# A change to a kernel

A Trainium2 kernel in Tile for eight cores. Each change is traced through the code before it is run; then its result is given, and at the end why.

## The inputs

From the reference program:

~~~python
D_MODEL = 1024
BATCH = 1
SEQ = 512
DEPTH = 1
CHUNK = 64
D_MIX = D_MODEL
HG_HEADS = 4
HG_DK = 128
HG_DV = 128
HG_WIDTH = HG_HEADS * HG_DV
AT_HEADS = 8
AT_DH = 64
AT_WIDTH = AT_HEADS * AT_DH
Q_RANK = 256
KV_RANK = 128
IDX_HEADS = 4
IDX_DH = 64
TOPK_MAX = 256
IN_SIZES = (
    HG_HEADS * HG_DK,
    HG_HEADS * HG_DK,
    HG_HEADS * HG_DV,
    HG_HEADS * HG_DV,
    Q_RANK,
    KV_RANK,
    IDX_DH,
    IDX_HEADS,
)
D_IN = sum(IN_SIZES)
IN_SPLITS = tuple(int(v) for v in np.cumsum(IN_SIZES)[:-1])
N_EXPERTS = 64
TOP_K = 8
N_GROUPS = 8
TOPK_GROUPS = 4
D_EXPERT = 256
D_SHARED = 256
ROUTED_SCALE = 2.5
ALPHA = (2.0 * DEPTH) ** 0.25
BETA = (8.0 * DEPTH) ** -0.25
LN_EPS = 1e-5
RMS_EPS = 1e-6
kernel_name = "hybrid_hgrn2_dsa_moe_deepnorm"
_drawn_inputs = setup_float32
def setup_float32(seed: int = 0) -> dict:
    key = jax.random.key(0)
    ks = jax.random.split(key, 32)
    f32 = jnp.float32
    L = DEPTH
    def nrm(k, shape, s):
        return jax.random.normal(k, shape, f32) * s
    return {
        "x": jax.random.normal(ks[0], (BATCH, SEQ, D_MODEL), f32),
        "w_in": nrm(ks[1], (L, D_MODEL, D_IN), D_MODEL ** -0.5),
        "hg_lb_logits": nrm(ks[2], (DEPTH + 1, HG_HEADS * HG_DK), 0.1),
        "hg_norm_g": 1.0 + nrm(ks[3], (L, HG_DV), 0.02),
        "q_norm_g": 1.0 + nrm(ks[4], (L, Q_RANK), 0.02),
        "w_q_up": nrm(ks[5], (L, Q_RANK, AT_WIDTH), Q_RANK ** -0.5),
        "w_qidx_up": nrm(ks[6], (L, Q_RANK, IDX_HEADS * IDX_DH), Q_RANK ** -0.5),
        "kv_norm_g": 1.0 + nrm(ks[7], (L, KV_RANK), 0.02),
        "w_kv_up": nrm(ks[8], (L, KV_RANK, 2 * AT_WIDTH), KV_RANK ** -0.5),
        "idx_ln_g": 1.0 + nrm(ks[9], (L, IDX_DH), 0.02),
        "idx_ln_b": nrm(ks[10], (L, IDX_DH), 0.02),
        "w_out": nrm(ks[11], (L, D_MIX, D_MODEL), BETA * D_MIX ** -0.5),
        "ln1_g": 1.0 + nrm(ks[12], (L, D_MODEL), 0.02),
        "ln1_b": nrm(ks[13], (L, D_MODEL), 0.02),
        "w_router": nrm(ks[14], (L, D_MODEL, N_EXPERTS), D_MODEL ** -0.5),
        "router_bias": nrm(ks[15], (L, N_EXPERTS), 0.01),
        "w_e_gate": nrm(ks[16], (L, N_EXPERTS, D_MODEL, D_EXPERT), D_MODEL ** -0.5),
        "w_e_up": nrm(ks[17], (L, N_EXPERTS, D_MODEL, D_EXPERT), D_MODEL ** -0.5),
        "w_e_down": nrm(ks[18], (L, N_EXPERTS, D_EXPERT, D_MODEL), BETA * D_EXPERT ** -0.5),
        "w_s_gate": nrm(ks[19], (L, D_MODEL, D_SHARED), D_MODEL ** -0.5),
        "w_s_up": nrm(ks[20], (L, D_MODEL, D_SHARED), D_MODEL ** -0.5),
        "w_s_down": nrm(ks[21], (L, D_SHARED, D_MODEL), BETA * D_SHARED ** -0.5),
        "ln2_g": 1.0 + nrm(ks[22], (L, D_MODEL), 0.02),
        "ln2_b": nrm(ks[23], (L, D_MODEL), 0.02),
    }
def setup_float32(seed=0):
    import zlib
    import numpy as np
    out = dict(_drawn_inputs(seed))
    spreads = {}
    factors = {'hg_lb_logits': 6.32,
     'hg_norm_g': 3.286,
     'kv_norm_g': 3.865,
     'ln2_g': 2.827,
     'ln2_b': 2.91}
    for name, (base, spread) in spreads.items():
        noise = np.random.default_rng([zlib.crc32(name.encode()), seed]).standard_normal(out[name].shape)
        drawn = base * np.exp(spread * noise) if base else spread * noise
        out[name] = __import__('jax').numpy.asarray(drawn.astype(out[name].dtype))
    for name, factor in factors.items():
        out[name] = (out[name] * factor).astype(out[name].dtype)
    return out
def setup_inputs():
    return {k: jnp.asarray(v).astype(jnp.bfloat16) for k, v in setup_float32(0).items()}
~~~

## The kernel

This version passes the check below. Parts that the changes do not touch are left out, as marked.

~~~python
# ... lines 1 to 3 stand in the diff
A = mybir.AluOpType
AF = mybir.ActivationFunctionType
AX = mybir.AxisListType
F32, BF, F16, U32, I32, U8 = dt.float32, dt.bfloat16, dt.float16, dt.uint32, dt.int32, dt.uint8
GROUPS = [list(range(8))]
ALPHA = 2.0 ** 0.25
# ... lines 10 to 16 stand in the diff
def input_shard_spec():
    e = ("core_a", "core_b", "hbm")
    return {
        "w_e_gate": (None, e, None, None),
# ... lines 21 to 23 left out
def kernel(tc, ins, outs):
    nc = tc.nc
    V, S, G, T, SP = nc.vector, nc.scalar, nc.gpsimd, nc.tensor, nc.sync
    out = outs[0]
    x = ins["x"]
    w_in = ins["w_in"]
    def dbg(name, ap):
# ... lines 31 to 37 stand in the diff
        ctx.enter_context(nc.allow_non_contiguous_dma(reason="small parameter loads"))
        ctx.enter_context(nc.allow_low_precision("fp16 activations"))
        pool = ctx.enter_context(tc.sbuf_pool(name="sb", bufs=1))
        ring = ctx.enter_context(tc.sbuf_pool(name="ring", bufs=2))
        psp = ctx.enter_context(tc.psum_pool(name="ps", bufs=8))
        dram = ctx.enter_context(tc.tile_pool(name="dr", bufs=1, space=bass.MemoryType.DRAM))
        def ps(shape, dtype=F32, name="pt", tag="b"):
            return psp.tile(shape, dtype, tag=tag, name=name, bufs=6 if tag == "b" else 1)
# ... lines 46 to 58 stand in the diff
                ALIAS[n] = tg
        def sb(shape, dtype, name):
            if DBG is not None and name not in SZ:
                import math
                SZ[name] = math.prod(shape[1:]) * dt.size(dtype)
            return pool.tile(shape, dtype, name=name, tag=ALIAS.get(name, name))
        S.preload_act_table_set("natural_log_exp_and_others")
        xT = sb([128, 8, 512], BF, "xT")
        w_dsa = sb([128, 8, 452], BF, "w_dsa")
        S.dma_start(out=w_dsa[:], in_=w_in[0, :, 2048:2500].rearrange("(k p) c -> p k c", p=128))
        for j in range(4):
            SP.dma_start_transpose(out=xT[:, :, j * 128:(j + 1) * 128], in_=x[0, j * 128:(j + 1) * 128, :])
# ... lines 71 to 73 left out
        def colslice(c0, n):
            return w_in[0][:, bass.ds(c0, n)].rearrange("(k p) c -> p k c", p=128)
        qng = sb([128, 2], BF, "qng")
        S.dma_start(out=qng[:], in_=ins["q_norm_g"][0].rearrange("(k p) -> p k", p=128))
        ilng = sb([128, 2, 64], BF, "ilng")
        S.dma_start(out=ilng[:, 0, :], in_=ins["idx_ln_g"][0].partition_broadcast(128))
        S.dma_start(out=ilng[:, 1, :], in_=ins["idx_ln_b"][0].partition_broadcast(128))
        w_qidx = sb([128, 2, 256], BF, "w_qidx")
        SP.dma_start(out=w_qidx[:], in_=ins["w_qidx_up"][0].rearrange("(k p) c -> p k c", p=128))
        SP.dma_start(out=w_f[:], in_=colslice(512 + head * 128, 128))
        kvng = sb([128, 1], BF, "kvng")
        SP.dma_start(out=kvng[:], in_=ins["kv_norm_g"][0].rearrange("(p o) -> p o", o=1))
        lbl = sb([128, 2], BF, "lbl")
        SP.dma_start(out=lbl[:], in_=ins["hg_lb_logits"][:, bass.ds(head * 128, 128)].rearrange("l p -> p l"))
        w_kv = sb([128, 1024], BF, "w_kv")
        SP.dma_start(out=w_kv[:], in_=ins["w_kv_up"][0])
        SP.dma_start(out=w_v[:], in_=colslice(1024 + pid * 64, 64))
# ... lines 91 to 121 stand in the diff
            wd.append(t_[:, 2, :])
        def load_expert(e, parts=(0, 1, 2)):
# ... lines 124 to 131 stand in the diff
        def warm(n, dep=None):
# ... lines 133 to 139 stand in the diff
        id16 = sb([128, 128], F16, "id16")
        G.tensor_copy(id16[:], ident[:])
        idbf = sb([128, 128], BF, "idbf")
        G.tensor_copy(idbf[:], ident[:])
# ... lines 144 to 146 left out
        G.tensor_copy(swp[:, 0:64], ident[:, 64:128])
        G.tensor_copy(swp[:, 64:128], ident[:, 0:64])
        dup = sb([128, 2, 128], F32, "dup")
        G.memset(dup[:], 0.0)
        for h in range(2):
            for a in range(2):
                G.tensor_copy(dup[64 * h:64 * h + 64, h, 64 * a:64 * a + 64], ident[64 * h:64 * h + 64, 64 * h:64 * h + 64])
        dupb = sb([128, 2, 128], BF, "dupb")
        G.tensor_copy(dupb[:], dup[:])
# ... lines 156 to 161 stand in the diff
        cmask = sb([128, 128], F32, "cmask")
        G.memset(cmask[:], 1.0)
        G.affine_select(out=cmask[:], in_=cmask[:], compare_op=A.is_ge, fill=0.0, base=0, pattern=[[1, 128]], channel_multiplier=-1)
        G.memset(cmask[0:64, 64:128], 0.0)
# ... lines 166 to 172 left out
        G.iota(tab[:], pattern=[[64, 8]], base=0, channel_multiplier=0, allow_small_or_imprecise_dtypes=True)
        p64 = sb([128, 1], F32, "p64")
        V.tensor_copy(p64[:], tab[:, bass.ds(pid, 1)])
        keyi = sb([128, 256], F32, "keyi")
        G.iota(keyi[0:64, :], pattern=[[1, 256]], base=0, channel_multiplier=0, allow_small_or_imprecise_dtypes=True)
        G.iota(keyi[64:128, :], pattern=[[1, 256]], base=256, channel_multiplier=0, allow_small_or_imprecise_dtypes=True)
        qcol = sb([128, 1], F32, "qcol")
        G.iota(qcol[0:64, :], pattern=[[0, 1]], base=0, channel_multiplier=1, allow_small_or_imprecise_dtypes=True)
        G.iota(qcol[64:128, :], pattern=[[0, 1]], base=0, channel_multiplier=1, allow_small_or_imprecise_dtypes=True)
        qpos = sb([128, 1], F32, "qpos")
        V.tensor_tensor(out=qpos[:], in0=qcol[:], in1=p64[:], op=A.add)
        V.tensor_scalar(out=qpos[:], in0=qpos[:], scalar1=-1.0, scalar2=0.0, op0=A.mult, op1=A.add)
        dist = sb([128, 256], F16, "dist")
        S.activation(out=dist[:], in_=keyi[:], func=AF.Abs, bias=qpos[:, 0:1])
        cm = sb([128, 256], F32, "cm")
        V.tensor_scalar(out=cm[:], in0=keyi[:], scalar1=p64[:, 0:1], scalar2=64.0, op0=A.subtract, op1=A.is_ge)
        V.tensor_scalar(out=cm[:], in0=cm[:], scalar1=NEG, scalar2=0.0, op0=A.mult, op1=A.add)
        V.scalar_tensor_tensor(out=cm[:], in0=keyi[:], scalar=-1e-30, in1=cm[:], op0=A.mult, op1=A.add)
        salibi = sb([128, 2, 4, 128], F16, "salibi")
        for p in range(4):
            for a in range(2):
                sl = 2.0 ** (-(2 * p + a + 1))
                V.tensor_scalar(out=salibi[:, :, p, 64 * a:64 * a + 64], in0=dup[:, :, 64 * a:64 * a + 64], scalar1=sl, scalar2=0.0, op0=A.mult, op1=A.add)
        qbd = sb([128, 4, 128], F16, "qbd")
# ... lines 197 to 218 stand in the diff
        S.activation(out=ld[:, 1:2], in_=ld[:, 1:2], func=AF.Ln, bias=1.0)
        S.activation(out=ld[:, 1:2], in_=ld[:, 1:2], func=AF.Exp, scale=-1.0)
        S.activation(out=ld[:, 2:3], in_=ld[:, 0:1], func=AF.Exp, scale=-1.0)
        S.activation(out=ld[:, 2:3], in_=ld[:, 2:3], func=AF.Ln, bias=1.0)
        V.tensor_scalar(out=ld[:, 2:3], in0=ld[:, 2:3], scalar1=-1.0, scalar2=0.0, op0=A.mult, op1=A.add)
        lb = ld[:, 1:2]
        ln1mlb = ld[:, 2:3]
        wkv16 = sb([128, 1024], F16, "wkv16")
        kvg32 = sb([128, 1], F32, "kvg32")
        V.tensor_copy(kvg32[:], kvng[:])
        V.tensor_scalar(out=wkv16[:], in0=w_kv[:], scalar1=kvg32[:, 0:1], scalar2=0.0, op0=A.mult, op1=A.add)
        qg32 = sb([128, 2], F32, "qg32")
        V.tensor_copy(qg32[:], qng[:])
        xoT = sb([128, 8, 128], BF, "xoT")
        for a in range(2):
            V.tensor_copy(xoT[:, :, 64 * a:64 * a + 64], xT[:, :, bass.ds(pid * 64, 64)])
        kn = sb([128, 4, 128], F16, "kn")
        cn = sb([128, 4, 128], F16, "cn")
        kst = sb([128, 4, 6], F32, "kst")
        kmv = sb([128, 4, 2], F32, "kmv")
        css = sb([128, 4], F32, "css")
        krs = sb([128, 4], F32, "krs")
        crs = sb([128, 4], F32, "crs")
# ... lines 242 to 253 stand in the diff
                T.matmul(pcq[:, m, :], lhsT=w_dsa[:, k, m * 128:(m + 1) * 128], rhs=xoT[:, k, 0:64], start=(k == 0), stop=(k == 7))
# ... lines 255 to 260 stand in the diff
        for m in range(2):
            T.matmul(pss[:], lhsT=ones[:], rhs=csq[:, m, :], start=(m == 0), stop=(m == 1))
        pf = ps([128, 512], name="pf")
        for k in range(8):
            T.matmul(pf[:], lhsT=w_f[:, k, :], rhs=xT[:, k, :], start=(k == 0), stop=(k == 7))
        qrs = sb([128, 64], F32, "qrs")
        S.activation(out=qrs[:], in_=pss[:], func=AF.Ln, scale=1.0 / 256, bias=eps_rms[:])
        S.activation(out=qrs[:], in_=qrs[:], func=AF.Exp, scale=-0.5)
# ... lines 269 to 273 left out
        S.activation(out=krs[:], in_=kmv[:, :, 1], func=AF.Ln, bias=eps_ln[:])
        S.activation(out=krs[:], in_=krs[:], func=AF.Exp, scale=-0.5)
        cqf = sb([128, 2, 64], F32, "cqf")
        for m in range(2):
            V.scalar_tensor_tensor(out=cqf[:, m, :], in0=pcq[:, m, :], scalar=qg32[:, m:m + 1], in1=qrs[:], op0=A.mult, op1=A.mult)
        cqh = sb([128, 2, 64], F16, "cqh")
        cql = sb([128, 2, 64], F16, "cql")
        S.copy(cqh[:], cqf[:])
        for j in range(4):
            src = pk[j // 2][:, j % 2, 128:192]
            V.tensor_scalar(out=kf[:, j, :], in0=src, scalar1=kmv[:, j, 0:1], scalar2=krs[:, j:j + 1], op0=A.subtract, op1=A.mult)
        V.tensor_tensor(out=cql[:], in0=cqf[:], in1=cqh[:], op=A.subtract)
        V.tensor_tensor(out=kf[:], in0=kf[:], in1=ilng[:, 0:1, :].to_broadcast([128, 4, 64]), op=A.mult)
        V.tensor_tensor(out=kf[:], in0=kf[:], in1=ilng[:, 1:2, :].to_broadcast([128, 4, 64]), op=A.add)
        S.copy(kn[:, :, 0:64], kf[:])
# ... lines 289 to 297 stand in the diff
            for k in range(2):
                for c in (cqh, cql):
                    T.matmul(pqi[:, h, :], lhsT=wqid[:, k, h, :, :].rearrange("p a c -> p (a c)"), rhs=c[:, k, :], start=(n == 0), stop=(n == 3))
                    n += 1
        qih = sb([128, 4, 64], F16, "qih")
        qil = sb([128, 4, 64], F16, "qil")
        S.copy(qih[:], pqi[:])
        V.tensor_tensor(out=qil[:], in0=pqi[:], in1=qih[:], op=A.subtract)
        kkT = sb([128, 512], F16, "kkT")
        pkt = ps([128, 512], F16, name="pkt")
        for j in range(4):
            T.transpose(pkt[:, j * 128:(j + 1) * 128], kn[:, j, :], id16[:])
        S.copy(kkT[:], pkt[:])
        xc = sb([128, 512], F32, "xc")
        V.tensor_scalar(out=xc[:], in0=pf[:], scalar1=-80.0, scalar2=0.0, op0=A.max, op1=A.add)
        rl = sb([128, 4, 256], F32, "rl")
        for p in range(2):
# ... lines 315 to 319 left out
            S.activation(out=rl[:, 2 * p:2 * p + 2, :], in_=pl[:], func=AF.Relu)
        scr = sb([128, 256], F32, "scr")
        acc_ = cm
        for h in range(4):
            dst = scr if h == 3 else sb([128, 256], F32, "wk" if h % 2 == 0 else "scr1")
            V.scalar_tensor_tensor(out=dst[:], in0=rl[:, h, :], scalar=widx[:, h:h + 1], in1=acc_[:], op0=A.mult, op1=A.add)
            acc_ = dst
        wk = sb([128, 256], F32, "wk")
        srt = sb([128, 16, 8], F32, "srt")
# ... lines 329 to 331 left out
        bcs = sb([128, 512], F32, "bcs")
        eq = sb([128, 512], F32, "eq")
        kinv = sb([128, 512], BF, "kinv")
        qdec = sb([128, 512], BF, "qdec")
# ... lines 336 to 349 stand in the diff
            S.activation(out=l1[:], in_=ef[:], func=AF.Ln, bias=1.0)
            S.activation(out=l2[:], in_=ef[:], func=AF.Ln, bias=1.0, scale=lb)
            G.tensor_tensor(out=l2[:], in0=l2[:], in1=l1[:], op=A.subtract)
            G.tensor_tensor(out=xc[:], in0=xc[:], in1=l1[:], op=A.add)
            pqh = H["pqh"] = ps([128, 512], name="pqh")
            for k in range(8):
                T.matmul(pqh[:], lhsT=w_q[:, k, :], rhs=xT[:, k, :], start=(k == 0), stop=(k == 7))
            pv = H["pv"] = ps([128, 4, 64], name="pv")
            for j in range(4):
                for k in range(8):
                    T.matmul(pv[:, j, :], lhsT=xT[:, k, j * 128:(j + 1) * 128], rhs=w_v[:, k, :], start=(k == 0), stop=(k == 7))
            for j in range(4):
                S.activation(out=junk[:], in_=pk[j // 2][:, j % 2, 0:128], func=AF.Square, accum_out=css[:, j:j + 1])
            S.activation(out=crs[:], in_=css[:], func=AF.Ln, scale=1.0 / 128, bias=eps_rms[:])
            S.activation(out=crs[:], in_=crs[:], func=AF.Exp, scale=-0.5)
            for j in range(4):
                S.activation(out=cn[:, j, :], in_=pk[j // 2][:, j % 2, 0:128], func=AF.Copy, scale=crs[:, j:j + 1])
        def b1():
# ... lines 368 to 372 left out
        def b2():
            S.activation(out=eq[:], in_=H["pqh"][:], func=AF.Exp, scale=-1.0)
            S.activation(out=eq[:], in_=eq[:], func=AF.Ln, bias=1.0)
            for p in range(2):
                t_ = ps([128, 512], name="pkk")
                T.matmul(t_[:], lhsT=wkv16[:, p * 128:(p + 1) * 128], rhs=ckT[:], start=True, stop=True)
                S.copy(kT[:, p, :], t_[:])
        def b3():
# ... lines 381 to 383 left out
            for p in range(2, 4):
                t_ = ps([128, 512], name="pkk")
                T.matmul(t_[:], lhsT=wkv16[:, p * 128:(p + 1) * 128], rhs=ckT[:], start=True, stop=True)
                S.copy(kT[:, p, :], t_[:])
        def b4():
# ... lines 389 to 395 left out
        def b6():
# ... lines 397 to 401 left out
            for j in range(2):
                t_ = ps([128, 512], name="pvv")
                T.matmul(t_[:], lhsT=ckT[:, j * 128:(j + 1) * 128], rhs=wkv16[:, 512:1024], start=True, stop=True)
                S.copy(va[:, j, :], t_[:])
        def b7():
# ... lines 407 to 411 left out
        def bt(c):
            S.activation(out=st[:, c, :], in_=H["ts"][:], func=AF.Copy, scale=plast[:, c - 1:c])
            if c < 7:
                nt = ring.tile([128, 64], F32, name="nt")
                V.scalar_tensor_tensor(out=nt[:], in0=H["ts"][:], scalar=plast[:, c - 1:c], in1=H["pg"][c % 2][:, c // 2, :], op0=A.mult, op1=A.add)
                H["ts"] = nt
        def bcp():
            V.copy_predicated(sc16[:], cmask8[:], H["psx"][:])
        def bva():
            for j in range(2, 4):
                t_ = ps([128, 512], name="pvv")
                T.matmul(t_[:], lhsT=ckT[:, j * 128:(j + 1) * 128], rhs=wkv16[:, 512:1024], start=True, stop=True)
                S.copy(va[:, j, :], t_[:])
            pq = ps([128, 4, 64], name="pq")
            for p in range(4):
                for k in range(2):
                    T.matmul(pq[:, p, :], lhsT=w_qup[:, k, p * 128:(p + 1) * 128], rhs=cqh[:, k, :], start=(k == 0), stop=(k == 1))
# ... lines 429 to 455 stand in the diff
            if r < 15:
                V.match_replace(out=wk[:], in_to_replace=srt[:, r, :], in_values=cur[:], imm_value=-3e38)
            cur = wk
            for fn in bg.get(r, ()):
                fn()
        psw = ps([128, 128], name="psw")
        srtf = srt[:].rearrange("p a b -> p (a b)")
        T.matmul(psw[:], lhsT=swp[:], rhs=srtf, start=True, stop=True)
        mrg = sb([128, 128], F32, "mrg")
        V.tensor_tensor(out=mrg[:], in0=srtf, in1=psw[:, ::-1], op=A.max)
        thr = sb([128, 1], F32, "thr")
        V.tensor_reduce(out=thr[:], in_=mrg[:], op=A.min, axis=AX.X)
        V.tensor_scalar(out=thr[:], in0=thr[:], scalar1=-1e29, scalar2=0.0, op0=A.max, op1=A.add)
        mneg = sb([128, 256], BF, "mneg")
        V.tensor_scalar(out=mneg[:], in0=scr[:], scalar1=thr[:, 0:1], scalar2=-NEG, op0=A.is_lt, op1=A.mult)
        dbg("scr", scr[:])
        dbg("mneg", mneg[:])
        oT = sb([128, 8, 64], F16, "oT")
# ... lines 474 to 477 left out
        for p in range(4):
            t_ = ps([128, 512], name="pS")
# ... lines 480 to 485 left out
        def at0(p):
# ... lines 487 to 489 left out
            pbs.append(pb)
        def at1(p):
            pb = pbs[p]
            V.reciprocal(out=rsm[:, p:p + 1], in_=sm[:, p:p + 1])
            V.tensor_scalar(out=pb[:], in0=pb[:], scalar1=rsm[:, p:p + 1], scalar2=0.0, op0=A.mult, op1=A.add)
            ppt = ps([128, 4, 128], F16, name="ppt")
            for j in range(4):
                T.transpose(ppt[:, j, :], pb[:, j * 128:(j + 1) * 128], id16[:])
            H["ppt%d" % p] = ppt
        def at2(p):
            pbT = sb([128, 4, 128], F16, "pbT%d" % (p % 2))
            (V.tensor_copy if p % 2 else S.copy)(pbT[:], H["ppt%d" % p][:])
            pov = ps([128, 128], name="pov")
            for j in range(4):
                T.matmul(pov[:], lhsT=va[:, j, p * 128:(p + 1) * 128], rhs=pbT[:, j, :], start=(j == 0), stop=(j == 3))
            H["pov%d" % p] = pov
# ... lines 506 to 553 stand in the diff
            V.bn_stats(stt[:], rr)
            V.bn_aggr(mv[:], stt[:])
            pst = ps([128, 4], name="pst" + tagn)
            T.matmul(pst[:, 0:2], lhsT=avg[:], rhs=mv[:], start=True, stop=True)
            T.matmul(pst[:, 2:3], lhsT=dif[:], rhs=mv[:, 0:1], start=True, stop=True)
            ms = sb([128, 4], F32, "lnms" + tagn)
            V.tensor_tensor(out=ms[:, 0:3], in0=pst[:, 0:3], in1=epsv[:], op=A.add)
            V.scalar_tensor_tensor(out=ms[:, 3:4], in0=ms[:, 2:3], scalar=ms[:, 2:3], in1=ms[:, 1:2], op0=A.mult, op1=A.add)
            if gi == 0:
                S.activation(out=ms[:, 3:4], in_=ms[:, 3:4], func=AF.Ln)
                S.activation(out=ms[:, 3:4], in_=ms[:, 3:4], func=AF.Exp, scale=-0.5)
            else:
# ... lines 566 to 581 stand in the diff
        hT = sb([128, 8, 64], F16, "hT")
        for h in range(2):
            V.tensor_copy(hT[:, 4 * h:4 * h + 4, :], pht[:, :, 64 * h:64 * h + 64])
        prt = ps([64, 64], name="prt")
        for k in range(8):
            T.matmul(prt[:], lhsT=hT[:, k, :], rhs=w_r[:, k, :], start=(k == 0), stop=(k == 7))
        rsc = sb([64, 64], F32, "rsc")
        S.activation(out=rsc[:], in_=prt[:], func=AF.Exp, scale=-1.0)
        V.tensor_scalar(out=rsc[:], in0=rsc[:], scalar1=1.0, scalar2=3e38, op0=A.add, op1=A.min)
        V.reciprocal(out=rsc[:], in_=rsc[:])
        rss = sb([64, 8, 8], F32, "rss")
        rssf = rss[:].rearrange("p g c -> p (g c)")
        V.tensor_tensor(out=rssf, in0=rsc[:], in1=rbias[:], op=A.add)
# ... lines 595 to 599 left out
        V.tensor_tensor(out=gsc[:, 0:8], in0=gtop[:, :, 0], in1=gtop[:, :, 1], op=A.add)
        m8 = sb([64, 8], F32, "m8")
        gr = sb([64, 12], F32, "gr")
        V.max(out=m8[:], in_=gsc[:])
        V.match_replace(out=gr[:], in_to_replace=m8[:], in_values=gsc[:], imm_value=-3e38)
        V.tensor_scalar(out=gr[:], in0=gr[:], scalar1=-2e38, scalar2=NEG, op0=A.is_gt, op1=A.mult)
        V.tensor_tensor(out=rss[:], in0=rss[:], in1=gr[:, 0:8].unsqueeze(2).to_broadcast([64, 8, 8]), op=A.add)
        V.max(out=m8[:], in_=rssf)
        rmr = sb([64, 64], F32, "rmr")
        V.match_replace(out=rmr[:], in_to_replace=m8[:], in_values=rssf, imm_value=-3e38)
        gat = sb([64, 64], F32, "gat")
        V.scalar_tensor_tensor(out=gat[:], in0=rmr[:], scalar=-2e38, in1=rsc[:], op0=A.is_lt, op1=A.mult)
        gsm = sb([64, 1], F32, "gsm")
        V.reduce_sum(out=gsm[:], in_=gat[:], axis=AX.X)
        V.reciprocal(out=gsm[:], in_=gsm[:])
        gout = sb([64, 8, 8], F32, "gout")
        V.tensor_scalar(out=gout[:].rearrange("p g c -> p (g c)"), in0=gat[:], scalar1=gsm[:, 0:1], scalar2=2.5, op0=A.mult, op1=A.mult)
# ... lines 617 to 622 stand in the diff
            for f in range(2):
                for k in range(8):
                    T.matmul(pp[:, f, :], lhsT=ww[:, k, f * 128:(f + 1) * 128], rhs=hT[:, k, :], start=(k == 0), stop=(k == 7))
        sgs = sb([128, 2, 64], F32, "sgs")
        S.activation(out=sgs[:], in_=psg[:], func=AF.Silu)
        sact = sb([128, 2, 64], F16, "sact")
        V.tensor_tensor(out=sact[:], in0=sgs[:], in1=psu[:], op=A.mult)
        psd = ps([128, 512], name="psd")
# ... lines 631 to 637 stand in the diff
        for a in range(2):
            G.affine_select(out=tri2[:, a, :], in_=tri2[:, a, :], compare_op=A.is_ge, fill=0.0, base=0, pattern=[[1, 64]], channel_multiplier=-1)
        onesb = sb([64, 128], BF, "onesb")
        G.memset(onesb[:], 1.0)
        dup64 = sb([64, 2, 64], F32, "dup64")
        for a in range(2):
            G.tensor_copy(dup64[:, a, :], ident[0:64, 0:64])
# ... lines 645 to 647 left out
        iot = sb([128, C], F32, "iot")
        G.iota(iot[:], pattern=[[1, C]], base=1, channel_multiplier=0, allow_small_or_imprecise_dtypes=True)
        tokm = sb([128, 4], F32, "tokm")
        G.iota(tokm[:], pattern=[[128, 4]], base=-511, channel_multiplier=1, allow_small_or_imprecise_dtypes=True)
        slotc = sb([128, 1], F32, "slotc")
        G.iota(slotc[:], pattern=[[0, 1]], base=512, channel_multiplier=1, allow_small_or_imprecise_dtypes=True)
        gmk = sb([64, 8, 8], F32, "gmk")
        V.tensor_scalar(out=gmk[:], in0=gin[:], scalar1=0.0, scalar2=1.0, op0=A.is_gt, op1=A.mult)
# ... lines 656 to 661 left out
        V.tensor_tensor_scan(out=cumr[:].rearrange("p e r -> p (e r)"), data0=rst[:].rearrange("p e r -> p (e r)"), data1=gme[:].rearrange("p e r -> p (e r)"), initial=0.0, op0=A.mult, op1=A.add)
        exb = sb([64, 8, 8], BF, "exb")
        V.tensor_tensor(out=exb[:].rearrange("p r e -> p e r"), in0=cumr[:], in1=gme[:], op=A.subtract)
# ... lines 665 to 671 left out
        for a in range(2):
            q = slice(64 * a, 64 * a + 64)
            V.tensor_copy(gt4[q], pp5[q, 1, :, a, :])
            V.scalar_tensor_tensor(out=posm[q], in0=gt4[q], scalar=0.0, in1=pp5[q, 0, :, a, :], op0=A.is_gt, op1=A.mult)
        vals = sb([128, 4, 8, 2], F16, "vals")
        V.tensor_tensor(out=vals[:, :, :, 0], in0=tokm[:].unsqueeze(2).to_broadcast([128, 4, 8]), in1=posm[:], op=A.subtract)
        V.tensor_copy(vals[:, :, :, 1], gt4[:])
        psl = ps([C, 8, 2], name="psl", tag="pm")
        idx = sb([C, 8], U32, "idx")
        gsl = sb([C, 8], F32, "gsl")
        xgs = []
        for e in range(8):
            oneh = sb([128, 4, C], BF, "oneh%d" % (e % 2))
# ... lines 685 to 690 stand in the diff
            G.indirect_dma_start(out=xg[:], out_offset=None, in_=hD[:, :], in_offset=bass.IndirectOffsetOnAxis(ap=idx[:, e:e + 1], axis=0))
            xgs.append(xg)
        def gather_t(e):
            pxt = ps([128, 8, C], F16, name="pxt")
            for k in range(8):
                T.transpose(pxt[:, k, :], xgs[e][:, k * 128:(k + 1) * 128], id16[0:C, 0:C])
            xgT = sb([128, 8, C], F16, "xgT%d" % (e % 2))
            V.tensor_copy(xgT[:], pxt[:])
            return xgT
        def gate_up(e, xgT):
            pgu = ps([128, 4, C], name="pgu")
            for (o, ww) in ((0, wg), (2, wu)):
# ... lines 703 to 705 left out
            sg = sb([128, 2, C], F32, "sg%d" % (e % 2))
# ... lines 707 to 710 left out
        def down(e, ha):
            ye = sb([C, 1024], BF, "ye%d" % (e % 2))
            for h in range(2):
                pd = ps([C, 512], name="pd")
                for f in range(2):
                    T.matmul(pd[:], lhsT=ha[:, f, :], rhs=wd[e][:, f * 1024 + 512 * h:f * 1024 + 512 * h + 512], start=(f == 0), stop=(f == 1))
                if h:
                    V.tensor_scalar(out=ye[:, 512:1024], in0=pd[:], scalar1=gsl[:, e:e + 1], scalar2=0.0, op0=A.mult, op1=A.add)
                else:
                    S.activation(out=ye[:, 0:512], in_=pd[:], func=AF.Copy, scale=gsl[:, e:e + 1])
            G.indirect_dma_start(out=accD[:, :], out_offset=bass.IndirectOffsetOnAxis(ap=idx[:, e:e + 1], axis=0), in_=ye[:], in_offset=None, compute_op=A.add)
# ... lines 722 to 724 left out
        for e in range(8):
            nh = gate_up(e + 1, xgT) if e < 7 else None
            if e < 6:
# ... lines 728 to 744 stand in the diff
~~~

## The check

Each version is built for the chip and then run in the instruction-level simulator with its race detector on. The run must end, and the outputs must be finite and agree with the reference within bounds. A version can fail by a data race, a semaphore race, a deadlock, NaN or inf, wrong values, a read of memory that it has not written, or a refusal by the build. The simulator fills memory that was never written with NaN and refuses most reads of bytes that still belong to an earlier tile. Tile gives a tile its slot at its first write; tiles of one tag take their slots in the order in which the code first writes them, while other ready work may be reordered; a deadlock over slots is found when the kernel is built. The race detector takes semaphore waits and drains, with what follows from them, as order. Queue order serves between TensorE's matmuls and transposes, except in the row-tile case below; on another engine it does not order a compute instruction's write after an earlier compute instruction's read, whatever the distance. It also counts as data races, when nothing orders them, two engines on one PSUM bank and 32-partition quadrant, reads included; two matmuls from different row tiles of one tiling mode into one bank and quadrant; and two Pool instructions in which different Q7 cores both read or both write the same 16 partitions, the cores being counted from each operand's start partition. A wait on an engine's compute instruction covers its earlier compute instructions. Most reads of SBUF or PSUM bytes last written under another tensor's name are refused, padding included.

## Change 1, to the kernel above

~~~diff
--- before.py
+++ after.py
@@ -1,3 +1,4 @@
+import numpy as np
 from concourse import mybir, bass
 from concourse.kernels.custom_comms import mesh
 dt = mybir.dt
@@ -10,7 +11,7 @@
 LN_EPS = 1e-5
 RMS_EPS = 1e-6
 NEG = -1e30
-C = 112
+C = 104
 NROW = 512 + 128
 DBG = None
 SIZES = {}
@@ -31,7 +32,8 @@
         if DBG is not None:
             DBG(name, ap)
     pid = nc.partition_id()
-    head = nc.snap(pid // 2) if hasattr(nc, "snap") else pid // 2
+    head = nc.snap(pid // 2)
+    hhalf = nc.snap(pid % 2)
     from contextlib import ExitStack
     ctx = ExitStack()
     with ctx:
@@ -46,13 +48,13 @@
         ALIAS = {}
         SZ = SIZES
         for tg, names in {
-            "A0": "xT we6a", "A1": "w_dsa we6b", "A4": "wx0 fin", "A2": "w_g we7a", "A3": "w_out prts",
-            "B0": "rl we5a", "B1": "kT we5b", "B2": "va we5c",
+            "A0": "xT we6a", "A1": "w_dsa we6b", "A4": "wx0 fin", "A2": "kva we7a", "A3": "w_out prts",
+            "B0": "rl lnp", "B1": "kkT oT", "B2": "st w_r",
             "C0": "xc xg4", "C1": "ef base", "C2": "l1 xg5", "C3": "l2 lnna xg6", "C4": "eq rr xg7",
             "C5": "bcs rr2", "C6": "zt lnnb", "C7": "w_q orow",
             "D0": "w_qup xg0", "D1": "w_kv xg1", "D2": "wqid ye0", "D3": "wkv16 ye1", "D4": "w_f xgT0", "D5": "smask xgT1",
             "D6": "gg xg3", "D7": "kf xg2", "D8": "salibi oneh0", "D9": "xoT oneh1",
-            "F0": "kn pb0 h16", "F1": "cn pb1 hT", "F8": "kinv pbT0", "F9": "qdec pbT1", "G1": "kit scr1", "F3": "cm oa", "F4": "keyi oar", "F5": "ckT on", "F6": "wk sg0", "F7": "scr sg1",
+            "F0": "kn pb0 h16", "F1": "cn pb1 hT", "F8": "kinv pbT0", "F9": "qdec pbT1", "G1": "kit scr1", "F3": "cm oa", "F5": "ckT on", "F6": "wk sg0", "F7": "scr sg1",
             "E0": "w_v ha0", "E1": "w_qidx ha1",
         }.items():
             for n in names.split():
@@ -91,31 +93,20 @@
         SP.dma_start(out=w_q[:], in_=colslice(head * 128, 128))
         w_qup = sb([128, 2, 512], BF, "w_qup")
         SP.dma_start(out=w_qup[:], in_=ins["w_q_up"][0].rearrange("(k p) c -> p k c", p=128))
-        hng = sb([64, 128], BF, "hng")
-        SP.dma_start(out=hng[:], in_=ins["hg_norm_g"][0].partition_broadcast(64))
-        w_g = sb([128, 8, 512], BF, "w_g")
-        SP.dma_start(out=w_g[:], in_=w_in[0, :, 1536:2048].rearrange("(k p) c -> p k c", p=128))
+        hng = sb([64, 64], BF, "hng")
+        SP.dma_start(out=hng[:], in_=ins["hg_norm_g"][0][bass.ds(hhalf * 64, 64)].partition_broadcast(64))
+        w_g = sb([128, 8, 64], BF, "w_g")
+        SP.dma_start(out=w_g[:], in_=colslice(1536 + pid * 64, 64))
         w_out = sb([128, 8, 1024], BF, "w_out")
         SP.dma_start(out=w_out[:], in_=ins["w_out"][0].rearrange("(k p) c -> p k c", p=128))
         xo = sb([128, 512], BF, "xo")
-        for h in range(2):
-            SP.dma_start(out=xo[64 * h:64 * h + 64, :], in_=x[0][bass.ds(pid * 64, 64), 512 * h:512 * h + 512])
-        lnp = sb([128, 4, 512], BF, "lnp")
-        for i, n in enumerate(("ln1_g", "ln1_b", "ln2_g", "ln2_b")):
-            for h in range(2):
-                SP.dma_start(out=lnp[64 * h:64 * h + 64, i, :], in_=ins[n][0, 512 * h:512 * h + 512].partition_broadcast(64))
-        w_r = sb([128, 8, 64], BF, "w_r")
-        SP.dma_start(out=w_r[:], in_=ins["w_router"][0].rearrange("(k p) c -> p k c", p=128))
         rbias = sb([64, 64], BF, "rbias")
-        SP.dma_start(out=rbias[:], in_=ins["router_bias"][0].partition_broadcast(64))
         w_sg = sb([128, 8, 256], BF, "w_sg")
-        SP.dma_start(out=w_sg[:], in_=ins["w_s_gate"][0].rearrange("(k p) c -> p k c", p=128))
         w_su = sb([128, 8, 256], BF, "w_su")
-        SP.dma_start(out=w_su[:], in_=ins["w_s_up"][0].rearrange("(k p) c -> p k c", p=128))
         w_sd = sb([128, 2, 1024], BF, "w_sd")
-        SP.dma_start(out=w_sd[:], in_=ins["w_s_down"][0].rearrange("(k p) c -> p k c", p=128))
+        lnp = w_r = None
         wg, wu, wd = [], [], []
-        for e in range(5):
+        for e in range(6):
             t_ = sb([128, 3, 2048], BF, "wx%d" % e)
             wg.append(t_[:, 0, :])
             wu.append(t_[:, 1, :])
@@ -124,8 +115,32 @@
             for i in parts:
                 n, t_, k = (("w_e_gate", wg, 8), ("w_e_up", wu, 8), ("w_e_down", wd, 2))[i]
                 SP.dma_start(out=t_[e].rearrange("p (k f) -> p k f", k=k), in_=ins[n][0, e].rearrange("(k p) f -> p k f", p=128))
-        for e in range(3):
-            load_expert(e)
+        for h in range(2):
+            SP.dma_start(out=xo[64 * h:64 * h + 64, :], in_=x[0][bass.ds(pid * 64, 64), 512 * h:512 * h + 512])
+        load_expert(0)
+        load_expert(1)
+        oar = sb([64, 8, 128], F16, "oar")
+        gate_t = dram.tile([64, 256], F16, name="gate_t")
+        def loads_after_oa():
+            nonlocal lnp, w_r
+            lnp = sb([128, 4, 512], BF, "lnp")
+            w_r = sb([128, 8, 64], BF, "w_r")
+            SP.dma_start(out=gate_t[:, 0:64], in_=oar[:, 0, 0:64])
+            for i, n in enumerate(("ln1_g", "ln1_b", "ln2_g", "ln2_b")):
+                for h in range(2):
+                    SP.dma_start(out=lnp[64 * h:64 * h + 64, i, :], in_=ins[n][0, 512 * h:512 * h + 512].partition_broadcast(64))
+            SP.dma_start(out=w_r[:], in_=ins["w_router"][0].rearrange("(k p) c -> p k c", p=128))
+            SP.dma_start(out=rbias[:], in_=ins["router_bias"][0].partition_broadcast(64))
+            SP.dma_start(out=w_sg[:], in_=ins["w_s_gate"][0].rearrange("(k p) c -> p k c", p=128))
+            SP.dma_start(out=w_su[:], in_=ins["w_s_up"][0].rearrange("(k p) c -> p k c", p=128))
+            SP.dma_start(out=w_sd[:], in_=ins["w_s_down"][0].rearrange("(k p) c -> p k c", p=128))
+            load_expert(2)
+            load_expert(3)
+            w6a = sb([128, 2, 2048], BF, "we6a")
+            w6b = sb([128, 2, 2048], BF, "we6b")
+            w7a = sb([128, 2, 2048], BF, "we7a")
+            for t_, l in ((w6a[:, 0, :], wg), (w6a[:, 1, :], wu), (w6b[:, 0, :], wd), (w6b[:, 1, :], wg), (w7a[:, 0, :], wu), (w7a[:, 1, :], wd)):
+                l.append(t_)
         cw = sb([128, 512], BF, "cw")
         G.memset(cw[:], 1.0)
         pwm = ps([128, 512], name="pwm", tag="w")
@@ -133,7 +148,20 @@
             l = cw[:, 0:16] if dep is None else dep
             for _ in range(n):
                 T.matmul(pwm[0:l.shape[-1], :], lhsT=l, rhs=cw[0:l.shape[0], :], start=True, stop=True)
-        warm(30)
+        warm(20)
+        epsv = sb([128, 3], F32, "epsv")
+        G.memset(epsv[:], 0.0)
+        G.memset(epsv[:, 1:2], LN_EPS)
+        mhalf = sb([128, 1], F32, "mhalf")
+        G.memset(mhalf[:], -0.5)
+        eps_ln = sb([128, 1], F32, "eps_ln")
+        G.memset(eps_ln[:], LN_EPS)
+        eps_rms = sb([128, 1], F32, "eps_rms")
+        G.memset(eps_rms[:], RMS_EPS)
+        hD = dram.tile([NROW, 1024], F16, name="hD")
+        accD = dram.tile([NROW, 1024], BF, name="accD")
+        zt = sb([128, 1024], BF, "zt")
+        G.memset(zt[:], 0.0)
         ident = sb([128, 128], F32, "ident")
         G.memset(ident[:], 0.0)
         G.affine_select(out=ident[:], in_=ident[:], compare_op=A.not_equal, fill=1.0, base=0, pattern=[[-1, 128]], channel_multiplier=1)
@@ -156,6 +184,10 @@
         avg = sb([128, 128], F32, "avg")
         G.tensor_tensor(out=avg[:], in0=ident[:], in1=swp[:], op=A.add)
         G.tensor_scalar(out=avg[:], in0=avg[:], scalar1=0.5, scalar2=1.0, op0=A.mult, op1=A.mult)
+        ah = float(np.float16(ALPHA))
+        alh = sb([128, 2, 128], F16, "alh")
+        G.tensor_scalar(out=alh[:, 0, :], in0=ident[:], scalar1=ah, scalar2=1.0, op0=A.mult, op1=A.mult)
+        G.tensor_scalar(out=alh[:, 1, :], in0=ident[:], scalar1=ALPHA - ah, scalar2=1.0, op0=A.mult, op1=A.mult)
         dif = sb([128, 128], F32, "dif")
         G.tensor_tensor(out=dif[:], in0=ident[:], in1=swp[:], op=A.subtract)
         G.tensor_scalar(out=dif[:], in0=dif[:], scalar1=0.5, scalar2=1.0, op0=A.mult, op1=A.mult)
@@ -197,22 +229,6 @@
         G.memset(qbd[:], 0.0)
         sc16 = sb([128, 4, 128], F16, "sc16")
         G.memset(sc16[:], 0.0)
-        hD = dram.tile([NROW, 1024], F16, name="hD")
-        accD = dram.tile([NROW, 1024], BF, name="accD")
-        zt = sb([128, 1024], BF, "zt")
-        G.memset(zt[:], 0.0)
-        SP.dma_start(out=hD[512:640, :].bitcast(BF), in_=zt[:])
-        for j in range(5):
-            SP.dma_start(out=accD[j * 128:(j + 1) * 128, :], in_=zt[:])
-        epsv = sb([128, 3], F32, "epsv")
-        G.memset(epsv[:], 0.0)
-        G.memset(epsv[:, 1:2], LN_EPS)
-        mhalf = sb([128, 1], F32, "mhalf")
-        G.memset(mhalf[:], -0.5)
-        eps_ln = sb([128, 1], F32, "eps_ln")
-        G.memset(eps_ln[:], LN_EPS)
-        eps_rms = sb([128, 1], F32, "eps_rms")
-        G.memset(eps_rms[:], RMS_EPS)
         ld = sb([128, 4], F32, "ld")
         V.tensor_tensor(out=ld[:, 0:1], in0=lbl[:, 1:2], in1=lbl[:, 0:1], op=A.subtract)
         S.activation(out=ld[:, 1:2], in_=ld[:, 0:1], func=AF.Exp)
@@ -242,12 +258,13 @@
         kf = sb([128, 4, 64], F32, "kf")
         junk = sb([128, 128], F32, "junk")
         pk = []
-        for hf in range(2):
+        def proj_k(hf):
             p = ps([128, 2, 192], name="pkv")
             for j in range(2):
                 for k in range(8):
                     T.matmul(p[:, j, :], lhsT=xT[:, k, (2 * hf + j) * 128:(2 * hf + j + 1) * 128], rhs=w_dsa[:, k, 256:448], start=(k == 0), stop=(k == 7))
             pk.append(p)
+        proj_k(0)
         pcq = ps([128, 2, 64], name="pcq")
         for m in range(2):
             for k in range(8):
@@ -255,6 +272,10 @@
         pwi = ps([128, 4], name="pwi", tag="pm")
         for k in range(8):
             T.matmul(pwi[:], lhsT=xoT[:, k, :], rhs=w_dsa[:, k, 448:452], start=(k == 0), stop=(k == 7))
+        proj_k(1)
+        wqid = sb([128, 2, 4, 2, 64], BF, "wqid")
+        for a in range(2):
+            S.copy(wqid[:, :, :, a, :], w_qidx[:].rearrange("p k (h c) -> p k h c", h=4))
         csq = sb([128, 2, 64], F32, "csq")
         S.activation(out=csq[:], in_=pcq[:], func=AF.Square)
         pss = ps([128, 64], name="pss")
@@ -289,9 +310,6 @@
         V.tensor_tensor(out=kn[:, :, 64:128], in0=kf[:], in1=kn[:, :, 0:64], op=A.subtract)
         widx = sb([128, 4], F32, "widx")
         S.activation(out=widx[:], in_=pwi[:], func=AF.Copy, scale=1.0 / 16)
-        wqid = sb([128, 2, 4, 2, 64], BF, "wqid")
-        for a in range(2):
-            G.tensor_copy(wqid[:, :, :, a, :], w_qidx[:].rearrange("p k (h c) -> p k h c", h=4))
         pqi = ps([128, 4, 64], name="pqi")
         for h in range(4):
             n = 0
@@ -336,14 +354,12 @@
         plast = sb([128, 8], F32, "plast")
         v16 = sb([128, 4, 64], F16, "v16")
         ckT = sb([128, 512], F16, "ckT")
-        kT = sb([128, 4, 512], F16, "kT")
-        va = sb([128, 4, 512], F16, "va")
+        kva = sb([128, 8, 512], F16, "kva")
+        kT, va = kva[:, 0:4, :], kva[:, 4:8, :]
         kit = sb([128, 4, 128], BF, "kit")
         st = sb([128, 8, 64], BF, "st")
-        oa = sb([64, 8, 64], F16, "oa")
-        oar = sb([64, 8, 64], F16, "oar")
+        oa = sb([64, 8, 128], F16, "oa")
         gg = sb([64, 512], F32, "gg")
-        g4 = gg[:].rearrange("p (h c) -> p h c", h=4)
         H = {}
         def b0():
             S.activation(out=ef[:], in_=xc[:], func=AF.Exp, scale=-1.0)
@@ -429,27 +445,32 @@
             for a in range(2):
                 S.activation(out=qbd[64 * a:64 * a + 64, :, 64 * a:64 * a + 64], in_=pq[64 * a:64 * a + 64, :, :], func=AF.Copy, scale=-0.125)
         def bgt():
-            pgt = ps([64, 512], name="pgt")
-            for k in range(8):
-                T.matmul(pgt[:], lhsT=xoT[:, k, 0:64], rhs=w_g[:, k, :], start=(k == 0), stop=(k == 7))
+            pgt = ps([64, 8, 64], name="pgt")
+            for c in range(8):
+                for k in range(8):
+                    T.matmul(pgt[:, c, :], lhsT=xT[:, k, c * 64:(c + 1) * 64], rhs=w_g[:, k, :], start=(k == 0), stop=(k == 7))
             H["pgt"] = pgt
-            S.activation(out=gg[:], in_=pgt[:], func=AF.Exp, scale=-1.0)
+            S.activation(out=gg[:], in_=pgt[:].rearrange("p c v -> p (c v)"), func=AF.Exp, scale=-1.0)
             S.activation(out=gg[:], in_=gg[:], func=AF.Ln, bias=1.0)
             S.activation(out=gg[:], in_=gg[:], func=AF.Exp, scale=-1.0)
+        def bgg():
+            V.tensor_tensor(out=gg[:], in0=gg[:], in1=H["pgt"][:].rearrange("p c v -> p (c v)"), op=A.mult)
+            G.tensor_tensor(out=oa[:, :, 64:128], in0=gg[:].rearrange("p (c v) -> p c v", c=8), in1=hng[:].unsqueeze(1).to_broadcast([64, 8, 64]), op=A.mult)
         def bpo():
             po = ps([64, 8, 64], name="po")
             for c in range(8):
                 T.matmul(po[:, c, :], lhsT=sc16[:, c // 2, 64 * (c % 2):64 * (c % 2) + 64], rhs=v16[:, c // 2, :], start=True, stop=(c == 0))
                 if c:
                     T.matmul(po[:, c, :], lhsT=qdec[:, c * 64:(c + 1) * 64], rhs=st[:, c, :], start=False, stop=True)
-            S.copy(oa[:], po[:])
-            dbg("oa", oa[:])
+            S.copy(oa[:, :, 0:64], po[:])
+            dbg("oa", oa[:, :, 0:64])
             mesh.tile_mesh_alltoall_device(tc, oar[:], oa[:], replica_groups=GROUPS)
-        def bgg():
-            V.tensor_tensor(out=gg[:], in0=gg[:], in1=H["pgt"][:], op=A.mult)
-            G.tensor_tensor(out=g4, in0=g4, in1=hng[:].unsqueeze(1).to_broadcast([64, 4, 128]), op=A.mult)
-        bg = {0: [b0], 1: [b1], 2: [b2], 4: [b3], 5: [b4], 8: [b6], 9: [b7, lambda: bt(1)], 10: [bcp, lambda: bt(2)], 11: [lambda: bt(3), bva],
-              12: [lambda: bt(4)], 13: [lambda: bt(5), lambda: bt(6)], 14: [lambda: bt(7), bpo, bgt], 15: [bgg]}
+            loads_after_oa()
+        def wm(r):
+            return lambda: warm(2, srt[:, r, :].bitcast(BF))
+        bg = {0: [b0], 1: [b1], 2: [b2], 3: [b3], 4: [b4], 5: [bgt], 7: [b6], 8: [b7, bgg, lambda: bt(1)], 9: [bcp, lambda: bt(2)],
+              10: [lambda: bt(3), lambda: bt(4), wm(9), bva], 11: [lambda: bt(5), lambda: bt(6), lambda: bt(7), bpo],
+              12: [wm(11)], 13: [wm(12)], 14: [wm(13)], 15: [wm(14)]}
         cur = scr
         for r in range(16):
             V.max(out=srt[:, r, :], in_=cur[:])
@@ -506,48 +527,39 @@
         def at3(p):
             for a in range(2):
                 S.copy(oT[64 * a:64 * a + 64, 4 + p, :], H["pov%d" % p][64 * a:64 * a + 64, 64 * a:64 * a + 64])
-        oarf = oar[:].rearrange("p r c -> p (r c)")
         ors = sb([64, 4], F32, "ors")
         on = sb([64, 4, 128], F16, "on")
-        def an0():
-            G.tensor_tensor(out=gg[:], in0=gg[:], in1=oarf, op=A.mult)
-            for h in range(4):
-                S.activation(out=junk[0:64, :], in_=oarf[:, 128 * h:128 * h + 128], func=AF.Square, accum_out=ors[:, h:h + 1])
-            S.activation(out=ors[:], in_=ors[:], func=AF.Ln, scale=1.0 / 128, bias=eps_rms[0:64])
-            S.activation(out=ors[:], in_=ors[:], func=AF.Exp, scale=-0.5)
-            G.tensor_tensor(out=on[:], in0=g4, in1=ors[:].unsqueeze(2).to_broadcast([64, 4, 128]), op=A.mult)
+        for h in range(4):
+            S.activation(out=junk[0:64, :].rearrange("p (a c) -> p a c", a=2), in_=oar[:, 2 * h:2 * h + 2, 0:64], func=AF.Square, accum_out=ors[:, h:h + 1])
+        S.activation(out=ors[:], in_=ors[:], func=AF.Ln, scale=1.0 / 128, bias=eps_rms[0:64])
+        S.activation(out=ors[:], in_=ors[:], func=AF.Exp, scale=-0.5)
+        for h in range(4):
+            V.scalar_tensor_tensor(out=on[:, h, :].rearrange("p (a c) -> p a c", a=2), in0=oar[:, 2 * h:2 * h + 2, 0:64], scalar=ors[:, h:h + 1], in1=oar[:, 2 * h:2 * h + 2, 64:128], op0=A.mult, op1=A.mult)
+        pm = ps([128, 512], name="pm", tag="pm")
         def an1():
-            pot = ps([128, 4, 64], F16, name="pot", tag="pm")
+            pot = ps([128, 4, 64], F16, name="pot")
             for h in range(4):
                 T.transpose(pot[:, h, :], on[:, h, :], id16[0:64, 0:64])
             V.tensor_copy(oT[:, 0:4, :], pot[:])
+        def out_proj(ks):
+            for k in ks:
+                for h in range(2):
+                    T.matmul(pm[64 * h:64 * h + 64, :], lhsT=oT[:, k, :], rhs=w_out[:, k, 512 * h:512 * h + 512], start=False, stop=(k == 7))
         stages = (at0, at1, at2, at3)
         for t_ in range(7):
             for s_ in (3, 2, 1, 0):
                 if 0 <= t_ - s_ < 4:
                     stages[s_](t_ - s_)
-            if t_ == 1:
-                an0()
-            if t_ == 5:
+            if t_ == 0:
                 an1()
-        gate_t = dram.tile([64, 64], F16, name="gate_t")
-        SP.dma_start(out=gate_t[:, :], in_=oar[:, 0, :])
-        for e in (3, 4):
-            load_expert(e)
-        w6a = sb([128, 2, 2048], BF, "we6a")
-        w6b = sb([128, 2, 2048], BF, "we6b")
-        w7a = sb([128, 2, 2048], BF, "we7a")
-        w5 = [sb([128, 2048], BF, "we5" + c) for c in "abc"]
-        for t_, l in ((w5[0][:], wg), (w5[1][:], wu), (w5[2][:], wd), (w6a[:, 0, :], wg), (w6a[:, 1, :], wu), (w6b[:, 0, :], wd), (w6b[:, 1, :], wg), (w7a[:, 0, :], wu), (w7a[:, 1, :], wd)):
-            l.append(t_)
-        load_expert(5, (0,))
-        load_expert(6)
-        load_expert(7)
+                for i in range(2):
+                    for h in range(2):
+                        T.matmul(pm[64 * h:64 * h + 64, :], lhsT=alh[:, i, 64 * h:64 * h + 64], rhs=xo[:], start=(i == 0), stop=False)
+            if t_ == 3:
+                out_proj(range(4))
         dbg("oT", oT[:])
-        pm = ps([128, 512], name="pm", tag="pm")
-        for k in range(8):
-            for h in range(2):
-                T.matmul(pm[64 * h:64 * h + 64, :], lhsT=oT[:, k, :], rhs=w_out[:, k, 512 * h:512 * h + 512], start=(k == 0), stop=(k == 7))
+        out_proj(range(4, 8))
+        warm(3)
         def layer_norm(rr, gi, dst, tagn):
             stt = sb([128, 6], F32, "lnst" + tagn)
             mv = sb([128, 2], F32, "lnmv" + tagn)
@@ -566,16 +578,21 @@
                 G.tensor_tensor(out=ms[:, 3:4], in0=ms[:, 3:4], in1=mhalf[:], op=A.pow)
             nrm = sb([128, 512], F32, "lnn" + tagn)
             V.tensor_scalar(out=nrm[:], in0=rr, scalar1=ms[:, 0:1], scalar2=ms[:, 3:4], op0=A.subtract, op1=A.mult)
-            V.tensor_tensor(out=nrm[:], in0=nrm[:], in1=lnp[:, gi, :], op=A.mult)
-            V.tensor_tensor(out=dst, in0=nrm[:], in1=lnp[:, gi + 1, :], op=A.add)
-        rr = sb([128, 512], F32, "rr")
-        V.scalar_tensor_tensor(out=rr[:], in0=xo[:], scalar=ALPHA, in1=pm[:], op0=A.mult, op1=A.add)
+            for c in ((slice(0, 512),) if gi == 0 else (slice(0, 256), slice(256, 512))):
+                V.tensor_tensor(out=nrm[:, c], in0=nrm[:, c], in1=lnp[:, gi, c], op=A.mult)
+                V.tensor_tensor(out=dst[:, c], in0=nrm[:, c], in1=lnp[:, gi + 1, c], op=A.add)
         h16 = sb([128, 512], F16, "h16")
-        layer_norm(rr[:], 0, h16[:], "a")
+        layer_norm(pm[:], 0, h16[:], "a")
+        warm(8)
         dbg("hrow", h16[:])
-        load_expert(5, (1, 2))
+        SP.dma_start(out=hD[512:640, :].bitcast(BF), in_=zt[:])
+        load_expert(4)
+        load_expert(5)
+        load_expert(6)
         hloc = hD[0:512, :]
         mesh.tile_mesh_allgather_device(tc, hloc, h16[:], "R (h t) c -> S (R t) (h c)", sizes={"h": 2}, replica_groups=GROUPS)
+        SP.dma_start(out=gate_t[0:1, 64:128], in_=hD[0:1, 0:64])
+        load_expert(7, (0, 1))
         pht = ps([128, 4, 128], F16, name="pht")
         for j in range(4):
             T.transpose(pht[:, j, :], h16[:, j * 128:(j + 1) * 128], id16[:])
@@ -617,6 +634,10 @@
         dbg("gates", gout[:])
         gin = sb([64, 8, 8], F32, "gin")
         mesh.tile_mesh_alltoall_device(tc, gin[:], gout[:], replica_groups=GROUPS)
+        SP.dma_start(out=gate_t[:, 128:144], in_=gin[:, 0, :].bitcast(F16))
+        load_expert(7, (2,))
+        for j in range(5):
+            SP.dma_start(out=accD[j * 128:(j + 1) * 128, :], in_=zt[:])
         psg = ps([128, 2, 64], name="psg")
         psu = ps([128, 2, 64], name="psu")
         for (pp, ww) in ((psg, w_sg), (psu, w_su)):
@@ -631,7 +652,7 @@
         for h in range(2):
             for f in range(2):
                 T.matmul(psd[64 * h:64 * h + 64, :], lhsT=sact[:, f, :], rhs=w_sd[:, f, 512 * h:512 * h + 512], start=(f == 0), stop=(f == 1))
-        base = sb([128, 512], F32, "base")
+        base = sb([128, 512], F16, "base")
         V.scalar_tensor_tensor(out=base[:], in0=h16[:], scalar=ALPHA, in1=psd[:], op0=A.mult, op1=A.add)
         tri2 = sb([64, 2, 64], BF, "tri2")
         G.memset(tri2[:], 1.0)
@@ -685,6 +706,7 @@
             V.tensor_tensor(out=oneh[:], in0=iot[:].unsqueeze(1).to_broadcast([128, 4, C]), in1=posm[:, :, e:e + 1].to_broadcast([128, 4, C]), op=A.is_equal)
             for j in range(4):
                 T.matmul(psl[:, e, :], lhsT=oneh[:, j, :], rhs=vals[:, j, e, :], start=(j == 0), stop=(j == 3))
+            warm(2, oneh[:, 0, 0:16])
             V.tensor_tensor(out=idx[:, e:e + 1], in0=psl[:, e, 0:1], in1=slotc[0:C, :], op=A.add)
             V.tensor_copy(gsl[:, e:e + 1], psl[:, e, 1:2])
             xg = sb([C, 1024], F16, "xg%d" % e)
@@ -728,17 +750,19 @@
                 xgT = gather_t(e + 2)
             down(e, ha)
             ha = nh
+        warm(36)
         prts = sb([128, 8, 512], BF, "prts")
         mesh.tile_mesh_alltoall_device(tc, prts[:], accD[0:512, :], "R (S t) (h c) -> S (h t) R c", sizes={"h": 2}, replica_groups=GROUPS)
-        psum_ = ps([128, 512], name="psum_")
+        psum_ = ps([128, 512], name="psum_", tag="pm")
+        T.matmul(psum_[:], lhsT=id16[:], rhs=base[:], start=True, stop=False)
         for r in range(8):
-            T.matmul(psum_[:], lhsT=idbf[:], rhs=prts[:, r, :], start=(r == 0), stop=(r == 7))
-        rr2 = sb([128, 512], F32, "rr2")
-        V.tensor_tensor(out=rr2[:], in0=base[:], in1=psum_[:], op=A.add)
+            T.matmul(psum_[:], lhsT=idbf[:], rhs=prts[:, r, :], start=False, stop=(r == 7))
         orow = sb([128, 512], BF, "orow")
-        layer_norm(rr2[:], 2, orow[:], "b")
+        layer_norm(psum_[:], 2, orow[:], "b")
         dbg("outr", orow[:])
-        fin = sb([128, 8, 512], BF, "fin")
-        mesh.tile_mesh_allgather_device(tc, fin[:], orow[:], "R p c -> S p R c", replica_groups=GROUPS)
-        for h in range(2):
-            (SP, S)[h].dma_start(out=out[0].rearrange("(r t) (h c) -> h t r c", r=8, h=2)[h], in_=fin[64 * h:64 * h + 64, :, :])
+        fin = sb([128, 2, 8, 256], BF, "fin")
+        for q in range(2):
+            mesh.tile_mesh_allgather_device(tc, fin[:, q], orow[:, 256 * q:256 * q + 256], "R p c -> S p R c", replica_groups=GROUPS, stream="f%d" % q)
+        for q in range(2):
+            for h in range(2):
+                (SP, S)[h].dma_start(out=out[0].rearrange("(r t) (h q c) -> h q t r c", r=8, h=2, q=2)[h, q], in_=fin[64 * h:64 * h + 64, q])
~~~

### Trace

1. Inventory in diff order.
   - `C` 112→104; `hhalf` added.
   - Tags: `A2` becomes `kva we7a`, `B0` `rl lnp`, `B1` `kkT oT`, `B2` `st w_r`; `oar` and `keyi` get their own tags.
   - `w_g` and `hng` shrink to 64 columns; expert tile `wx5` added.
   - Late loads move into `loads_after_oa`, gated by a DMA out of `oar`.
   - Constants and `zt` memset move up; `alh` added.
   - `proj_k` is split around `pcq`/`pwi`; `wqid` is built on ScalarE.
   - `kT`/`va` become views of `kva`; `oa`/`oar` become [64,8,128], carrying the gate.
   - `bgt`/`bgg` are reshaped, `bg` rescheduled; `wm` warms on `srt`.
   - The residual goes through `alh` into `pm`; `pot` moves to tag `b`.
   - `layer_norm` reads PSUM and splits columns; hD, accD and expert loads move.
   - `base` becomes F16 and is added on TensorE; `fin` is sent as two halves with `stream="f%d"`.

2. Expert lists. Six `wx` tiles fill indices 0..5. The appends give wg[6]=w6a0, wu[6]=w6a1, wd[6]=w6b0, wg[7]=w6b1, wu[7]=w7a0, wd[7]=w7a1. Loads: 0 and 1 early, 2 and 3 after `oa`, 4 to 6 after LN1, then `load_expert(7, (0, 1))` and `(2,)`. Every part is loaded once before `gate_up` or `down` uses it.

3. Does any shared tag order a new tile before its old one is finished?
   - `lnp` (4·512·2 = 4096 B) follows `rl` (4·256·4 = 4096 B), last read in the score chain before round 0; `lnp` is written in round 11.
   - `w_r` (1024 B) follows `st` (1024 B). All `bt` writes and the `po` matmuls precede `loads_after_oa()` inside `bpo`.
   - `oT` follows `kkT`, read only by the index matmuls.
   - `we7a` is declared in round 11 while `kva` is still read by attention. The slot is taken at the first write, `load_expert(7, (0, 1))`, after LN1. No cycle.
   - `oa` follows `cm`, which the first score step consumed; `bgg` first writes `oa` in round 8.

4. SBUF growth in bytes: +12288 (`wx5`), +2048 (`oar`), +1024 (`F3`), +1024 (`w_g`), +512 (`alh`), −128 (`hng`); against −3072 (`B1`), −3072 (`B2`), −4096 (`lnp`), −1024 (`w_r`), −1024 (`oT`). Net +4480, less small savings from `C`. Left-out lines prevent an exact total; the large printed tiles come to roughly 200 KB against about 212992 B usable. Nothing shows an overflow.

5. Gate and exchange. `bgt` for c=0, 3 and 7 writes `pgt[:, c, :]`, 64 tokens by this core's 64 gate columns, one bank of 2048 B. Each c starts with its own start flag in that bank, but the previous c is complete, and a start clears bits, not data. `bgg` then fills `oa[:, :, 64:128]` and `bpo` fills `0:64`, so the exchange sends only written bytes. Core r returns columns 64r, so `oar[:, 2h:2h+2]` is head h, and `hhalf*64` picks the matching half of the norm gain. Both exponents and the gate product are as before. GpSimd reads SBUF `gg` and `hng`, not PSUM. Legal.

6. PSUM slots of tag `b` (6). Around round 8: `pgt`, `psx`, two `pg`, plus one transient `pvv`; `bgg` frees `pgt` before the later tiles. Early on, `pk0`, `pcq`, `pk1`, `pss`, `pf`, `pqi` make six; `pkt` takes a slot whose readers (`pcq`, `pss`) come before it. No first write needs a later instruction to free its slot, as far as printed.

7. `pm`. For h=0 and h=1 the `i == 0` matmul starts partitions 0-63 and 64-127, different quadrants, so neither clears the other. Then i=1, k=0..7 accumulate with start False. The matmul yields row 64h+m of `xo` times `ah`, then times the remainder, so ALPHA is kept. In between, transposes go to other banks. `out_proj(range(4))` at t_=3 reads `oT[:, 0:4]`, written by `an1` at t_=0; k=4..7 come after `at3(3)` at t_=6. Closed.

8. `psum_`: `id16` times `base` has start=True over the bank, then eight `idbf` matmuls accumulate. Tag `pm` was last used by `psl`, consumed by `idx`/`gsl`. F16 `base` holds values of a few units, so its rounding is small. `bn_stats` and `tensor_scalar` take a single PSUM tensor each, legal on VectorE.

9. Does `warm(2, srt[:, r, :].bitcast(BF))` read bad data? Row r=9 is written in round 9 and read in round 10; r=14 is read in round 15. The memory is written and the shape is [128,16]. The low half of a float32 score, taken as bf16, has an all-ones exponent about once in 256 values, so with 1024 scores per row NaN in `pwm` is likely. Nothing printed reads `pwm`, and each warm matmul starts afresh in the bank of tag `w`. The outputs stay untouched; only a finiteness test on every intermediate would object. This stays open as a risk.

10. Does C=104 drop tokens? An expert with more than 104 tokens loses those past slot 104, since `iot` runs 1..C. The mean is 512·8/64 = 64. The real maximum depends on the data. A slot s without a token gives row 512+s, at most 615, inside NROW=640. `pxt` takes 8·104·2 = 1664 B and `pgu` 4·104·4 = 1664 B, within a bank. Run length 104 is even, so the F16 transposes land correctly.

11. DRAM order. `hD[512:640]` and `accD` zeros come from `zt`, memset early and kept until `lnnb`. The accumulating scatters follow the `accD` zeros in program order, and both are tracked accesses of one tile. The `gate_t` writes cover columns 0:64, 64:128 and 128:144, disjoint. The SP queue waits on `oar`, whose exchange is issued before it in `bpo`, and nothing the exchange needs is printed behind that wait.

12. `fin`: q=0 and q=1 write `fin[:, q]`, and the output view `(h q c)` gives [64,8,256] per piece, matching `fin[64h:64h+64, q]`. Separate stream names keep the two gathers' state apart; the helper's inside is not printed. `wx0` is last read in expert 0.

13. Forecast: no certain fault on the printed lines. The riskiest new access is the `srt` bitcast into `pwm`, closed for the outputs by the fact that nothing printed reads `pwm`; after it come the capacity of 104 and the helper's streams. A pass is more likely than not; next come NaN on the way and wrong values.

Verdict before the run: it passes the check (chance of passing: 69 in 100).

### Result

The version produced NaN or inf.

~~~text
concourse.bass_interp.WorkerFailure: Worker process crashed during simulation: 2 (exit code 1), 3 (exit code 1), 4 (exit code 1), 5 (exit code 1), 6 (exit code 1), 7 (exit code 1), 8 (exit code 1)
Worker 2 raised bass_rust.NonfiniteError: the PE array's copy of I-822's weights has 2 nan elements, 0.09765625%
(The other workers' errors are in this exception's `raised`, and on stderr.)
~~~

## Trying a fix

Step 9 found it: 2 NaN of 128·16 = 2048 weights is the message's 0.09765625%, the size of `srt[:, r, :].bitcast(BF)`. An unread `pwm` does not excuse NaN weights. The odd bf16 elements are the scores' upper halves, finite for finite scores, and keep the dependency.

~~~diff
--- before.py
+++ after.py
@@ -468,5 +468,5 @@
             loads_after_oa()
         def wm(r):
-            return lambda: warm(2, srt[:, r, :].bitcast(BF))
+            return lambda: warm(2, srt[:, r, :].bitcast(BF)[:, 1::2])
         bg = {0: [b0], 1: [b1], 2: [b2], 3: [b3], 4: [b4], 5: [bgt], 7: [b6], 8: [b7, bgg, lambda: bt(1)], 9: [bcp, lambda: bt(2)],
               10: [lambda: bt(3), lambda: bt(4), wm(9), bva], 11: [lambda: bt(5), lambda: bt(6), lambda: bt(7), bpo],
~~~

Each upper half keeps the float32 exponent, so masked scores near -1e30 stay finite, and 128 of them sum to about -1.3e32. The operand becomes [128, 8], and `warm` sizes its output from that shape. The `oneh` warm-up holds only 0 and 1. No space is added. The remaining risks are the stepped slice as weights, and a later fault hidden by the crash, such as a race around the moved loads, the capacity of 104 or the two `fin` streams. Chance of passing: 77 in 100.

The patched version produced NaN or inf.

~~~text
concourse.bass_interp.WorkerFailure: Worker process crashed during simulation: 1 (exit code 1), 3 (exit code 1), 5 (exit code 1), 7 (exit code 1), 8 (exit code 1)
Worker 1 raised bass_rust.NonfiniteError: gin_1085 has 5 nan elements, 0.48828125%
(The other workers' errors are in this exception's `raised`, and on stderr.)
~~~

### A second try, on top of the first

The first try's fault is gone: no NaN weights are reported, and the run now stops at a later one that it hid. Five NaN at 0.48828125% make 1024 elements, while `gin` holds 64·8·8 = 4096 float32. The added gating DMA reads `gin[:, 0, :].bitcast(F16)`, which is 64·16 = 1024 F16 elements. Every gate's lower half is mantissa bits; taken as F16, five ones in its exponent field mean NaN or inf, though the gates are sound. Trace step 11 checked only the columns. The DMA must read the same bytes as float32, so that its wait on the exchange stays; a float32 DRAM tile of its own gives that without a cast or a reinterpretation. The other gating DMAs read F16 data as F16, and `zt` holds zeros.

~~~diff
--- before.py
+++ after.py
@@ -635,5 +635,6 @@
         gin = sb([64, 8, 8], F32, "gin")
         mesh.tile_mesh_alltoall_device(tc, gin[:], gout[:], replica_groups=GROUPS)
-        SP.dma_start(out=gate_t[:, 128:144], in_=gin[:, 0, :].bitcast(F16))
+        gate_g = dram.tile([64, 8], F32, name="gate_g")
+        SP.dma_start(out=gate_g[:, :], in_=gin[:, 0, :])
         load_expert(7, (2,))
         for j in range(5):
~~~

Source and destination are now both float32 [64, 8], so the SP queue may issue the copy, and finite gates read as finite. The DMA keeps its place behind the exchange and ahead of `load_expert(7, (2,))`. It costs 2048 bytes of DRAM and no SBUF. No other printed narrowing bitcast remains besides the `srt` one, already mended. Still unproved are the later stages: the scatters onto `accD`, the capacity of 104 and the two `fin` streams. Chance of passing: 79 in 100.

The patched version passed the check.

The run confirms that both non-finite reads are gone and that no further fault lay behind the second; it proves nothing for a chip, where it was not run. As far as the printed lines show, the patch changes no output, since nothing reads what the warm-ups and the gating copies write; it changes only the values that they read. The patch cures both at their source and adds no order: each warm-up still depends on its row of `srt`, and the float32 copy still waits for `gin`. It gives up eight of the sixteen warm-up weight columns. The first hunk passed only together with the second.

## Why change 1 failed

Two refusals, both known from the messages, decide the case: a non-finite stationary operand of a matmul, and a non-finite element in what a DMA reads under its view's dtype, whether or not the result is used.

Before the change, the printed `warm(30)` read only ones from `cw`, and the printed gating copy read F16 `oar` as F16. On a chip the outputs would be unharmed: nothing printed reads `pwm` or `gate_t`.

The trace in hindsight. Step 9's "Nothing printed reads `pwm`" is true; it went wrong in resting on that and leaving the NaN at "This stays open as a risk". It wrote that "only a finiteness test on every intermediate would object", but a test of the matmul's weights was enough, and the check lists NaN or inf as a failure of the run beside its demand that "the outputs must be finite". With up to about four NaN expected in each of five `wm` operands on each core, a finite run was very improbable. Step 13 then said the risk was "closed for the outputs" and called no fault certain.

For the `gin` copy, the question missing from step 11 was what its view turns the values into, the same question that step 9 had asked of `srt`.

Step 4's sum leaves out the former own slots of `kkT` and `st`, 1024 bytes each, so +4480 should be about +2432. The space verdict stands, since the patched version built and ran.

To carry over. When a warm-up matmul or ordering copy takes live float32 data through a bitcast to a narrower float type, work out how many halves decode as NaN or inf, and count a non-finite matmul operand or DMA source as a failure under this simulator even if its result is never read.
